# A change to a kernel

A Trainium2 kernel in Tile. Each change is traced through the code before it is run; then its result is given, and at the end why.

## The inputs

From the reference program:

~~~python
D_MODEL = 1024
BATCH = 1
SEQ = 512
DEPTH = 1
N_META = 16
D_RNN = 1280
RNN_BLOCK = 128
N_RNN_BLOCKS = D_RNN // RNN_BLOCK
RNN_CONV = 4
LRU_C = 8.0
RET_HEADS = 4
RET_DK = D_MODEL // RET_HEADS
RET_DV = 2 * RET_DK
RET_CHUNK = 128
ROPE_BASE = 10000.0
D_FF = 3 * D_MODEL
FFN_CONV = 3
EPS = 1e-6
IN_WIDTHS = (D_RNN, D_RNN, RET_HEADS * RET_DK, RET_HEADS * RET_DK,
             RET_HEADS * RET_DV, RET_HEADS * RET_DV, D_MODEL, D_MODEL)
D_IN = sum(IN_WIDTHS)
IN_SPLITS = tuple(sum(IN_WIDTHS[:i + 1]) for i in range(len(IN_WIDTHS) - 1))
kernel_name = 'hybrid_rglru_retention_convffn'
_drawn_inputs = setup_inputs
def setup_inputs(seed: int = 0) -> dict:
    key = jax.random.key(seed)
    ks = jax.random.split(key, 24)
    f32 = jnp.float32
    def nrm(k, shape, scale):
        return jax.random.normal(k, shape, f32) * scale
    u = jax.random.uniform(ks[10], (DEPTH, D_RNN), f32, 0.9, 0.999)
    a_base = u ** (1.0 / LRU_C)
    lru_lambda = jnp.log(a_base) - jnp.log1p(-a_base)
    return {
        'x': nrm(ks[0], (BATCH, SEQ, D_MODEL), 1.0),
        'meta_tokens': nrm(ks[1], (N_META, D_MODEL), 1.0),
        'norm_mix_g': 1.0 + nrm(ks[2], (DEPTH, D_MODEL), 0.01),
        'w_in': nrm(ks[3], (DEPTH, D_MODEL, D_IN), D_MODEL ** -0.5),
        'rnn_conv_w': nrm(ks[4], (DEPTH, RNN_CONV, D_RNN), RNN_CONV ** -0.5),
        'rnn_conv_b': nrm(ks[5], (DEPTH, D_RNN), 0.01),
        'rg_a_w': nrm(ks[6], (DEPTH, N_RNN_BLOCKS, RNN_BLOCK, RNN_BLOCK), RNN_BLOCK ** -0.5),
        'rg_a_b': nrm(ks[7], (DEPTH, D_RNN), 0.01),
        'rg_x_w': nrm(ks[8], (DEPTH, N_RNN_BLOCKS, RNN_BLOCK, RNN_BLOCK), RNN_BLOCK ** -0.5),
        'rg_x_b': nrm(ks[9], (DEPTH, D_RNN), 0.01),
        'lru_lambda': lru_lambda,
        'w_branch_rnn': nrm(ks[11], (DEPTH, D_RNN, D_MODEL), D_RNN ** -0.5),
        'w_branch_ret': nrm(ks[12], (DEPTH, RET_HEADS * RET_DV, D_MODEL), (RET_HEADS * RET_DV) ** -0.5),
        'w_out': nrm(ks[13], (DEPTH, D_MODEL, D_MODEL), D_MODEL ** -0.5),
        'norm_ffn_g': 1.0 + nrm(ks[14], (DEPTH, D_MODEL), 0.01),
        'w_up': nrm(ks[15], (DEPTH, D_MODEL, 2 * D_FF), D_MODEL ** -0.5),
        'ffn_conv_w': nrm(ks[16], (DEPTH, FFN_CONV, 2 * D_FF), FFN_CONV ** -0.5),
        'ffn_conv_b': nrm(ks[17], (DEPTH, 2 * D_FF), 0.01),
        'w_down': nrm(ks[18], (DEPTH, D_FF, D_MODEL), D_FF ** -0.5),
        'norm_final_g': 1.0 + nrm(ks[19], (D_MODEL,), 0.01),
    }
def setup_inputs(seed=0):
    import zlib
    import numpy as np
    out = dict(_drawn_inputs(seed))
    spreads = {}
    factors = {'norm_mix_g': 7.023,
     'rnn_conv_b': 3.202,
     'rg_a_b': 40.959,
     'rg_x_b': 33.898,
     'norm_ffn_g': 34.042,
     'ffn_conv_b': 33.389,
     'norm_final_g': 32.203}
    for name, (base, spread) in spreads.items():
        noise = np.random.default_rng([zlib.crc32(name.encode()), seed]).standard_normal(out[name].shape)
        drawn = base * np.exp(spread * noise) if base else spread * noise
        out[name] = __import__('jax').numpy.asarray(drawn.astype(out[name].dtype))
    for name, factor in factors.items():
        out[name] = (out[name] * factor).astype(out[name].dtype)
    return out
~~~

## The kernel

This version passes the check below.

~~~python
from contextlib import ExitStack
import concourse.bass as bass
import concourse.tile as tile
from concourse import mybir
from concourse.masks import make_identity
from concourse._compat import with_exitstack
F32 = mybir.dt.float32
F16 = mybir.dt.float16
AF = mybir.ActivationFunctionType
ORDERED = {mybir.EngineType.PE, mybir.EngineType.Activation, mybir.EngineType.DVE}
ALU = mybir.AluOpType
P = 128
T = 528
NM = 16
SEQ = 512
D = 1024
KD = D // P
DR = 1280
NR = DR // P
HEADS = 4
DFF = 3072
KF = DFF // P
T0 = NM - 2
TQ = T - T0
EPS = 1e-6
SW = 2.0 ** 8
S_XN = 4.0
S_XR = 4.0
S_QK = 4.0
S_S = 1.0
S_V = 4.0
S_OA = 1.0
S_OB = 4.0
S_MX = 1.0
S_X2 = 1.0
S_ACT = 2.0 ** -4
JB = [(b * P, min(P, T - b * P)) for b in range(5)]
I0 = [max(T0, j0) for j0, _ in JB]
SOFF = [0]
for _i0 in I0:
    SOFF.append(SOFF[-1] + T - _i0)
SC = SOFF[-1]
@with_exitstack
def hybrid_block_kernel(ctx, tc, x, meta, norm_mix_g, w_in, conv_w, conv_b, rg_a_w, rg_a_b,
                        rg_x_w, rg_x_b, lam, w_brnn, w_bret, w_out, norm_ffn_g, w_up,
                        fconv_w, fconv_b, w_down, norm_final_g, rope_t, decay_t, out):
    nc = tc.nc
    const = ctx.enter_context(tc.tile_pool(name="const", bufs=1))
    big = ctx.enter_context(tc.tile_pool(name="big", bufs=11))
    wraw = ctx.enter_context(tc.tile_pool(name="wraw", bufs=2))
    wsp = ctx.enter_context(tc.tile_pool(name="wsp", bufs=5))
    work = ctx.enter_context(tc.tile_pool(name="work", bufs=8))
    small = ctx.enter_context(tc.tile_pool(name="small", bufs=4))
    psum_scope = ExitStack()
    psum = psum_scope.enter_context(tc.tile_pool(name="psum", bufs=4, space=bass.MemoryType.PSUM))
    def bigt(shape, dtype, name):
        return big.tile(shape, dtype, name=name, tag="big")
    def wtile(name):
        return work.tile([P, T], F32, name=name, tag="w")
    def acc(name):
        return psum.tile([P, 2, 512], F32, name=name, tag="acc")
    def split(hi, lo, src, s):
        nc.scalar.activation(hi, src, AF.Copy, scale=s)
        nc.vector.scalar_tensor_tensor(lo, src, s, hi, op0=ALU.mult, op1=ALU.subtract)
    last_load = [None]
    def load(dst, src):
        if last_load[0] is None:
            last_load[0] = nc.sync.dma_start(dst, src)
        else:
            with tc.issue_after(last_load[0].ins):
                last_load[0] = nc.sync.dma_start(dst, src)
    def kmaj(w, k0, nk, c0, ncol):
        return w[k0 * P:(k0 + nk) * P, c0:c0 + ncol].rearrange("(k p) c -> p k c", p=P)
    units = []
    def unit(nk, ncol, parts):
        units.append((nk, ncol, parts))
        return len(units) - 1
    o_ur, o_ug, o_q, o_k, o_v, o_gr, o_ga, o_gb = 0, 1280, 2560, 3584, 4608, 6656, 8704, 9728
    u_ur = []
    for n in range(2):
        u_ur.append((unit(8, P, [(0, 0, kmaj(w_in, 0, 8, o_ur + P * n, P))]), 0))
    for i in range(1, 5):
        u = unit(8, 256, [(0, 0, kmaj(w_in, 0, 8, o_ur + 256 * i, 256))])
        u_ur += [(u, 0), (u, P)]
    u_q, u_k = [], []
    for h in range(HEADS):
        u_q.append(unit(8, 256, [(0, 0, kmaj(w_in, 0, 8, o_q + 256 * h, 256))]))
        u_k.append(unit(8, 256, [(0, 0, kmaj(w_in, 0, 8, o_k + 256 * h, 256))]))
    u_ug = [unit(8, 256, [(0, 0, kmaj(w_in, 0, 8, o_ug + 256 * i, 256))]) for i in range(5)]
    u_v, u_gr = {}, {}
    def add_v(h):
        u_v[h] = [unit(4, 512, [(0, 0, kmaj(w_in, 4 * a, 4, o_v + 512 * h, 512))]) for a in range(2)]
    def add_gr(h):
        u_gr[h] = [unit(8, 256, [(0, 0, kmaj(w_in, 0, 8, o_gr + 512 * h + 256 * a, 256))]) for a in range(2)]
    add_v(0)
    add_v(1)
    add_gr(0)
    add_v(2)
    add_gr(1)
    add_v(3)
    add_gr(2)
    add_gr(3)
    u_g, u_ba, u_bb = [], [], []
    for c in range(KD):
        u_g.append(unit(8, 256, [(0, 0, kmaj(w_in, 0, 8, o_ga + P * c, P)),
                                 (0, P, kmaj(w_in, 0, 8, o_gb + P * c, P))]))
        u_ba.append(unit(10, P, [(0, 0, kmaj(w_brnn, 0, 10, P * c, P))]))
        u_bb.append(unit(16, P, [(0, 0, kmaj(w_bret, 0, 16, P * c, P))]))
    u_out = [unit(2, 1024, [(0, 0, kmaj(w_out, 2 * a, 2, 0, 1024))]) for a in range(4)]
    u_up = []
    for j in range(12):
        u_up.append([unit(8, 256, [(0, 0, kmaj(w_up, 0, 8, a * DFF + 256 * j, 256))]) for a in range(2)])
    u_dn = [unit(2, 1024, [(0, 0, kmaj(w_down, 2 * a, 2, 0, 1024))]) for a in range(12)]
    wviews = []
    def unit_load(pieces=2):
        nk, ncol, parts = units[len(wviews)]
        raw = wraw.tile([P, 2048], F32, name="raw")
        wt = wsp.tile([P, 2, 2048], F16, name="wt")
        n = nk * ncol
        rv = raw[:, :n].rearrange("p (k c) -> p k c", k=nk)
        for k0, c0, ap in parts:
            load(rv[:, k0:k0 + ap.shape[1], c0:c0 + ap.shape[2]], ap)
        wviews.append([wt[:, a, :n].rearrange("p (k c) -> p k c", k=nk) for a in range(2)])
        hf = n // pieces
        def step(a):
            sl = slice(a * hf, (a + 1) * hf)
            return lambda: split(wt[:, 0, sl], wt[:, 1, sl], raw[:, sl], SW)
        return [step(a) for a in range(pieces)]
    def prefetch(upto):
        while len(wviews) < min(upto, len(units)):
            for step in unit_load():
                step()
    AHEAD = 3
    def get(u):
        prefetch(u + AHEAD)
        return wviews[u]
    eps_t = const.tile([P, 1], F32, name="eps_t")
    nc.vector.memset(eps_t, EPS)
    warm = const.tile([P, 1], F32, name="warm")
    nc.scalar.activation(warm, eps_t, AF.Sqrt)
    ident = const.tile([P, P], F32, name="ident")
    make_identity(nc, ident)
    ones = const.tile([P, P], F32, name="ones")
    nc.vector.memset(ones, 1.0)
    vt1 = const.tile([P, P], F32, name="vt1")
    vt2 = const.tile([P, 144], F32, name="vt2")
    xh = bigt([P, KD, T + 3], F16, "xh")
    xl = bigt([P, KD, T + 3], F16, "xl")
    nc.vector.memset(xh[:, :, 0:3], 0.0)
    nc.vector.memset(xl[:, :, 0:3], 0.0)
    gmix = bigt([P, D], F32, "gmix")
    def rms_scale(src, rows, name):
        junk = work.tile([P, D], F16, name="junk", tag="w")
        ss = small.tile([P, 1], F32, name="ss")
        nc.scalar.activation(junk[:rows], src, AF.Square, accum_out=ss[:rows])
        sd = small.tile([P, 1], F32, name="sd")
        nc.scalar.activation(sd[:rows], ss[:rows], AF.Sqrt, scale=1.0 / D, bias=eps_t[:rows])
        rs = small.tile([P, 1], F32, name="rs")
        nc.vector.reciprocal(rs[:rows], sd[:rows])
        return rs
    def norm_rows(src, rows, g_bc, xn):
        rs = rms_scale(src, rows, "n")
        for a in range(2):
            sl = slice(a * 512, (a + 1) * 512)
            nc.vector.scalar_tensor_tensor(xn[:rows, sl], src[:, sl], rs[:rows], g_bc[:rows, sl],
                                           op0=ALU.mult, op1=ALU.mult)
    def norm_transpose(rows, xhd, xld, s, xn):
        pt = acc("ptr")
        pv = pt.rearrange("p a (b c) -> p (a b) c", c=P)
        for a in range(2):
            for k in range(4 * a, 4 * a + 4):
                nc.tensor.transpose(pv[:, k, :rows], xn[:rows, k * P:(k + 1) * P], ident[:rows, :rows])
            sl = slice(4 * a, 4 * a + 4)
            split(xhd[:, sl], xld[:, sl], pv[:, sl, :rows], s)
    def norm_tile(src, rows, g_bc, xhd, xld, s, xn):
        norm_rows(src, rows, g_bc, xn)
        norm_transpose(rows, xhd, xld, s, xn)
    x2 = x.rearrange("o t d -> (o t) d")
    xin = []
    for i in range(2):
        xt = bigt([P, 2, D], F32, f"xin{i}")
        xin.append(xt)
    xmeta = bigt([P, D], F32, "xmeta")
    load(xin[0][:, 0], x2[0:P])
    load(gmix, norm_mix_g.partition_broadcast(P))
    load(xmeta[:NM], meta)
    load(xin[0][:, 1], x2[P:2 * P])
    wa_steps = unit_load()
    load(xin[1][:, 0], x2[2 * P:3 * P])
    wb_steps = unit_load()
    load(xin[1][:, 1], x2[3 * P:4 * P])
    xn_t = [bigt([P, 2, D], F32, f"xn{i}") for i in range(2)]
    def project(ps, wv, col, x_h, x_l, halves, nk, k0=0, start=True, stop=True):
        wh, wl = wv
        for k in range(nk):
            for a, (w_, x_) in enumerate(((wh, x_h), (wh, x_l), (wl, x_h))):
                for hf, (c0, n) in enumerate(halves):
                    nc.tensor.matmul(ps[:, hf, :n], w_[:, k, col:col + P], x_[:, k0 + k, c0:c0 + n],
                                     start=start and k == 0 and a == 0,
                                     stop=stop and k == nk - 1 and a == 2)
    XF = 3
    HR = [(0, 267), (264, 267)]
    HT = [(XF, 264), (XF + 264, 264)]
    HQ = [(XF + T0, 257), (XF + T0 + 257, 257)]
    def project_half(ps, wv, col, x_h, x_l, halves, hf):
        wh, wl = wv
        c0, n = halves[hf]
        for k in range(KD):
            for a, (w_, x_) in enumerate(((wh, x_h), (wh, x_l), (wl, x_h))):
                nc.tensor.matmul(ps[:, hf, :n], w_[:, k, col:col + P], x_[:, k, c0:c0 + n],
                                 start=k == 0 and a == 0, stop=k == KD - 1 and a == 2)
    early = {}
    def first_half(n):
        early[n] = ps = acc("ps")
        u, col = u_ur[n]
        project_half(ps, wviews[u], col, xh, xl, HR, 0)
    def xn_slot(i):
        return xn_t[(i + 1) % 2][:, ((i + 1) // 2) % 2]
    def first_rows(i):
        if i < 0:
            norm_rows(xmeta[:NM], NM, gmix, xn_t[0][:, 0])
        else:
            norm_rows(xin[i // 2][:, i % 2], P, gmix, xn_slot(i))
    def first_transpose(i):
        if i < 0:
            norm_transpose(NM, xh[:, :, 3:3 + NM], xl[:, :, 3:3 + NM], S_XN, xn_t[0][:, 0])
        else:
            c0 = 3 + NM + P * i
            norm_transpose(P, xh[:, :, c0:c0 + P], xl[:, :, c0:c0 + P], S_XN, xn_slot(i))
    with tc.manual_schedule(engines=ORDERED):
        first_rows(0)
        first_rows(-1)
        first_transpose(0)
        first_rows(1)
        first_transpose(-1)
        for step in wa_steps:
            step()
        first_transpose(1)
        first_rows(2)
        first_half(0)
        for step in wb_steps:
            step()
        first_transpose(2)
        first_rows(3)
        first_half(1)
        w1_steps = unit_load(4)
        for step in w1_steps[:2]:
            step()
        first_transpose(3)
        for step in w1_steps[2:]:
            step()
        first_half(2)
    v1 = work.tile([P, T], F32, name="v1", tag="w")
    v2 = work.tile([P, T], F32, name="v2", tag="w")
    nc.gpsimd.dma_start(v1[0:40, 0:P], conv_w.rearrange("j (n p) -> (j n) p", p=P))
    nc.gpsimd.dma_start(v1[40:50, 0:P], conv_b.rearrange("(n p) -> n p", p=P))
    nc.gpsimd.dma_start(v1[50:60, 0:P], rg_a_b.rearrange("(n p) -> n p", p=P))
    nc.gpsimd.dma_start(v1[60:70, 0:P], rg_x_b.rearrange("(n p) -> n p", p=P))
    nc.gpsimd.dma_start(v1[70:80, 0:P], lam.rearrange("(n p) -> n p", p=P))
    nc.gpsimd.dma_start(v1[80:128, 0:P], fconv_b.rearrange("(n p) -> n p", p=P))
    fcw = fconv_w.rearrange("j (n p) -> (j n) p", p=P)
    nc.gpsimd.dma_start(v2[:, 0:P], fcw[0:P])
    nc.gpsimd.dma_start(v2[0:16, P:2 * P], fcw[P:144])
    nc.gpsimd.dma_start(v2[16:24, P:2 * P], norm_ffn_g.rearrange("(n p) -> n p", p=P))
    pt = acc("ptr")
    nc.tensor.transpose(pt[:, 0, 0:P], v1[:, 0:P], ident)
    nc.tensor.transpose(pt[:, 0, P:2 * P], v2[:, 0:P], ident)
    nc.tensor.transpose(pt[:, 0, 2 * P:2 * P + 24], v2[0:24, P:2 * P], ident[0:24, 0:24])
    nc.vector.tensor_copy(vt1, pt[:, 0, 0:P])
    nc.vector.tensor_scalar_mul(vt2, pt[:, 0, P:P + 144], 1.0 / (SW * S_X2))
    gfT = const.tile([P, KD], F32, name="gfT")
    nc.vector.tensor_copy(gfT, pt[:, 0, 2 * P + 16:2 * P + 24])
    b_conv, b_a, b_x, b_ff = vt1[:, 40:50], vt1[:, 50:60], vt1[:, 60:70], vt1[:, 80:128]
    cwr = const.tile([P, 40], F32, name="cwr")
    nc.vector.tensor_scalar_mul(cwr, vt1[:, 0:40], 1.0 / (SW * S_XN))
    lv = vt1[:, 70:80]
    sp = const.tile([P, 8, NR], F32, name="sp")
    nc.vector.tensor_scalar(sp[:, 0], lv, -1.0, 0.0, op0=ALU.mult, op1=ALU.max)
    nc.scalar.activation(sp[:, 1], lv, AF.Abs)
    nc.scalar.activation(sp[:, 2], sp[:, 1], AF.Exp, scale=-1.0)
    nc.vector.tensor_scalar_add(sp[:, 3], sp[:, 2], 2.0)
    nc.vector.reciprocal(sp[:, 4], sp[:, 3])
    nc.vector.tensor_mul(sp[:, 4], sp[:, 4], sp[:, 2])
    nc.vector.tensor_mul(sp[:, 5], sp[:, 4], sp[:, 4])
    nc.vector.memset(sp[:, 6], 1.0 / 15.0)
    for m in (13, 11, 9, 7, 5, 3, 1):
        nc.vector.tensor_mul(sp[:, 6], sp[:, 6], sp[:, 5])
        nc.vector.tensor_scalar_add(sp[:, 6], sp[:, 6], 1.0 / m)
    nc.vector.tensor_mul(sp[:, 6], sp[:, 6], sp[:, 4])
    nc.vector.scalar_tensor_tensor(sp[:, 7], sp[:, 6], 2.0, sp[:, 0], op0=ALU.mult, op1=ALU.add)
    cneg = const.tile([P, NR], F32, name="cneg")
    cpos = const.tile([P, NR], F32, name="cpos")
    nc.vector.tensor_scalar_mul(cneg, sp[:, 7], -8.0)
    nc.vector.tensor_scalar_mul(cpos, sp[:, 7], 8.0)
    half_r = [bigt([P, 5, T], F32, f"r{i}") for i in range(2)]
    half_t = [bigt([P, 5, T], F32, f"t{i}") for i in range(2)]
    half_x = [bigt([P, 5, T], F32, f"xr{i}") for i in range(2)]
    def part(hv, n):
        return hv[n // 5][:, n % 5]
    gw = {}
    for nm, src in (("a", rg_a_w), ("x", rg_x_w)):
        raw = wraw.tile([P, 2048], F32, name="raw")
        wt = const.tile([P, 2, NR, P], F16, name="gw" + nm)
        rv = raw[:, :DR].rearrange("p (n j) -> p n j", n=NR)
        load(rv, src.rearrange("n i j -> i n j"))
        for a in range(2):
            sl = slice(5 * a, 5 * a + 5)
            split(wt[:, 0, sl], wt[:, 1, sl], rv[:, sl], SW)
        gw[nm] = wt
    xr_split = {}
    def rnn_conv(n):
        if n in early:
            ps = early.pop(n)
            u, col = u_ur[n]
            project_half(ps, wviews[u], col, xh, xl, HR, 1)
        else:
            ps = acc("ps")
            u, col = u_ur[n]
            project(ps, get(u), col, xh, xl, HR, KD)
        xr = part(half_x, n)
        xv = xr.rearrange("p (a b) -> p a b", a=2)
        nc.scalar.activation(xv, ps[:, :, 3:267], AF.Identity, scale=cwr[:, 30 + n:31 + n], bias=b_conv[:, n:n + 1])
        for j in (2, 1, 0):
            nc.vector.scalar_tensor_tensor(xv, ps[:, :, j:j + 264], cwr[:, 10 * j + n:10 * j + n + 1], xv,
                                           op0=ALU.mult, op1=ALU.add)
        xs = work.tile([P, 2, 1, T], F16, name="xs", tag="w")
        split(xs[:, 0, 0], xs[:, 1, 0], xr, S_XR)
        xr_split[n] = xs
    def rnn_gates(n):
        xs = xr_split.pop(n)
        xr = part(half_x, n)
        for nm, bias, dst in (("a", b_a, part(half_r, n)), ("x", b_x, None)):
            ps = acc("ps")
            wv = [gw[nm][:, a, n:n + 1] for a in range(2)]
            project(ps, wv, 0, xs[:, 0], xs[:, 1], [(0, 264), (264, 264)], 1)
            if dst is None:
                dst = wtile("gi")
            nc.scalar.activation(dst.rearrange("p (a b) -> p a b", a=2), ps[:, :, :264], AF.Sigmoid,
                                 scale=1.0 / (SW * S_XR), bias=bias[:, n:n + 1])
            if nm == "x":
                nc.vector.tensor_mul(xr, xr, dst)
    def rnn_decay(n):
        r, t = part(half_r, n), part(half_t, n)
        nc.scalar.activation(t, r, AF.Tanh, scale=cpos[:, n:n + 1])
        nc.scalar.activation(r, r, AF.Exp, scale=cneg[:, n:n + 1])
        a2 = wtile("a2")
        nc.vector.tensor_mul(a2, r, r)
        nc.vector.scalar_tensor_tensor(t, a2, 1.0, t, op0=ALU.add, op1=ALU.mult)
    def rnn_scan(n):
        r, t, xr = part(half_r, n), part(half_t, n), part(half_x, n)
        nc.scalar.activation(t, t, AF.Sqrt)
        nc.vector.tensor_mul(t, t, xr)
        nc.vector.tensor_tensor_scan(xr, r, t, 0.0, op0=ALU.mult, op1=ALU.add)
    for n in range(NR):
        rnn_conv(n)
        if n > 0:
            rnn_gates(n - 1)
    rope = bigt([P, 2, T], F32, "rope")
    nc.sync.dma_start(rope, rope_t.rearrange("a p t -> p a t"))
    qk = []
    def rotary(u, dst, halves, n, c0, s):
        wv = get(u)
        pp = []
        for m in range(2):
            ps = acc("ps")
            project(ps, wv, m * P, xh, xl, halves, KD)
            pp.append(ps)
        nh = n // 2
        cs = rope[:, 0, c0:c0 + n].rearrange("p (a b) -> p a b", a=2)
        sn = rope[:, 1, c0:c0 + n].rearrange("p (a b) -> p a b", a=2)
        for m in range(2):
            t1, t2 = wtile("t1"), wtile("t2")
            v1_ = t1[:, :n].rearrange("p (a b) -> p a b", a=2)
            v2_ = t2[:, :n].rearrange("p (a b) -> p a b", a=2)
            nc.vector.tensor_mul(v1_, pp[m][:, :, :nh], cs)
            nc.vector.tensor_mul(v2_, pp[1 - m][:, :, :nh], sn)
            nc.vector.tensor_tensor(t1[:, :n], t1[:, :n], t2[:, :n], op=ALU.subtract if m == 0 else ALU.add)
            split(dst[:, m, 0, :n], dst[:, m, 1, :n], t1[:, :n], s)
    for h in range(HEADS):
        t = bigt([P, 2, 2, 2, T], F16, f"qk{h}")
        qk.append(t)
        rotary(u_q[h], t[:, 0], HQ, TQ, T0, S_QK / (SW * S_XN))
        if h == 0:
            rnn_gates(NR - 1)
            for n in range(NR):
                rnn_decay(n)
        rotary(u_k[h], t[:, 1], HT, T, 0, S_QK / 16.0 / (SW * S_XN))
        if h == 1:
            for n in range(NR):
                rnn_scan(n)
    oah = bigt([P, NR, TQ], F16, "oah")
    oal = bigt([P, NR, TQ], F16, "oal")
    for n in range(NR):
        ps = acc("ps")
        project(ps, get(u_ug[n // 2]), (n % 2) * P, xh, xl, HQ, KD)
        g = wtile("g")
        nc.scalar.activation(g[:, :TQ].rearrange("p (a b) -> p a b", a=2), ps[:, :, :257], AF.Gelu_apprx_tanh,
                             scale=1.0 / (SW * S_XN))
        nc.vector.tensor_mul(g[:, :TQ], g[:, :TQ], part(half_x, n)[:, T0:])
        split(oah[:, n], oal[:, n], g[:, :TQ], S_OA)
    dec = bigt([P, HEADS, T + NM], F32, "dec")
    nc.sync.dma_start(dec, decay_t.rearrange("h p t -> p h t"))
    sc = []
    def scores(h):
        if h % 2 == 0:
            st2 = bigt([P, 2, 2, SC], F16, f"sc{h}")
            sc.extend([st2[:, 0], st2[:, 1]])
        st = sc[h]
        q, k = qk[h][:, 0], qk[h][:, 1]
        krep = work.tile([P, 2, 2, P], F16, name="krep", tag="w")
        for m in range(2):
            nc.vector.tensor_copy(krep[:, m].rearrange("p a (r t) -> p a r t", t=NM),
                                  k[:, m, :, None, T - NM:T].broadcast_to([P, 2, P // NM, NM]))
        def group(pieces):
            ps = acc("ps")
            for bank, b, c0, n in pieces:
                j0 = JB[b][0]
                i = 0
                for m in range(2):
                    for kk, qq in ((0, 0), (0, 1), (1, 0)):
                        kv = k[:, m, kk, j0:j0 + P] if b < 4 else krep[:, m, kk]
                        nc.tensor.matmul(ps[:, bank, :n], kv,
                                         q[:, m, qq, I0[b] - T0 + c0:I0[b] - T0 + c0 + n],
                                         start=i == 0, stop=i == 5)
                        i += 1
            for bank, b, c0, n in pieces:
                dc = I0[b] - JB[b][0] + c0 if b < 4 else T
                f = wtile("sf")
                nc.vector.scalar_tensor_tensor(f[:, :n], ps[:, bank, :n], S_S / (S_QK * S_QK),
                                               dec[:, h, dc:dc + n], op0=ALU.mult, op1=ALU.mult)
                o = SOFF[b] + c0
                split(st[:, 0, o:o + n], st[:, 1, o:o + n], f[:, :n], 1.0)
        group([(0, 0, 0, 257), (1, 0, 257, 257)])
        group([(0, 1, 0, T - I0[1]), (1, 2, 0, T - I0[2])])
        group([(0, 3, 0, T - I0[3]), (1, 4, 0, T - I0[4])])
    for h in range(HEADS):
        scores(h)
    xlast = const.tile([P, KD, 2, NM], F16, name="xlast")
    nc.vector.tensor_copy(xlast[:, :, 0], xh[:, :, XF + T - NM:XF + T])
    nc.vector.tensor_copy(xlast[:, :, 1], xl[:, :, XF + T - NM:XF + T])
    vv, oraw, rstd, ob = {}, {}, {}, {}
    def values(h):
        vt = bigt([P, 2, 5, 512], F16, f"v{h}")
        wa, wb = get(u_v[h][0]), get(u_v[h][1])
        for b, (j0, nb) in enumerate(JB):
            if b % 2 == 0:
                ps = acc("ps")
            pb = ps[:, b % 2]
            i = 0
            if b == 4:
                for r, wr in enumerate((wa, wb)):
                    for a in range(2):
                        for g in range(4):
                            m = 2 * NM if a == 0 else NM
                            xs = xlast[:, 4 * r + g].rearrange("p a t -> p (a t)")
                            nc.tensor.matmul(pb[32 * g:32 * g + m], xs[:, :m], wr[a][:, g],
                                             start=r == 0 and a == 0, stop=r == 1 and a == 1,
                                             tile_position=(0, 32 * g))
                split(vt[:, 0, b], vt[:, 1, b], pb, S_V / (SW * S_XN))
                continue
            for k in range(KD):
                w_h, w_l = (wa if k < 4 else wb)
                for x_, w_ in ((xh, w_h), (xh, w_l), (xl, w_h)):
                    nc.tensor.matmul(pb, x_[:, k, XF + j0:XF + j0 + nb], w_[:, k % 4], start=i == 0, stop=i == 23)
                    i += 1
            split(vt[:, 0, b], vt[:, 1, b], pb, S_V / (SW * S_XN))
        vv[h] = vt
    def retention_out(h):
        vt, st = vv.pop(h), sc[h]
        ot = bigt([P, 4, TQ], F32, f"or{h}")
        ssum = wtile("ssum")
        for d in range(4):
            ps = acc("ps")
            for hf in range(2):
                lo_i, hi_i = T0 + 257 * hf, T0 + 257 * (hf + 1)
                todo = []
                for b in range(5):
                    s0 = max(I0[b], lo_i)
                    if s0 < hi_i:
                        for va, sa in ((0, 0), (0, 1), (1, 0)):
                            todo.append((b, s0, va, sa))
                for i, (b, s0, va, sa) in enumerate(todo):
                    o = SOFF[b] + s0 - I0[b]
                    nc.tensor.matmul(ps[:, hf, s0 - lo_i:257], vt[:, va, b, d * P:(d + 1) * P],
                                     st[:, sa, o:o + hi_i - s0], start=i == 0, stop=i == len(todo) - 1)
            un = 1.0 / (S_V * S_S)
            pv = ps[:, :, :257]
            nc.vector.tensor_scalar_mul(ot[:, d].rearrange("p (a b) -> p a b", a=2), pv, un)
            sq = ssum if d == 0 else wtile("sq")
            nc.scalar.activation(sq[:, :TQ].rearrange("p (a b) -> p a b", a=2), pv, AF.Square, scale=un)
            if d > 0:
                nc.vector.tensor_add(ssum[:, :TQ], ssum[:, :TQ], sq[:, :TQ])
        oraw[h], rstd[h] = ot, ssum
    def head_norm(h):
        ssum = rstd[h]
        ps = acc("ps")
        for hf in range(2):
            nc.tensor.matmul(ps[:, hf, :257], ones, ssum[:, hf * 257:(hf + 1) * 257], start=True, stop=True)
        rt = work.tile([P, T], F32, name="rt", tag="rt", bufs=2)
        nc.scalar.activation(rt[:, :TQ].rearrange("p (a b) -> p a b", a=2), ps[:, :, :257], AF.Sqrt,
                             scale=1.0 / 512.0, bias=eps_t)
        nc.vector.reciprocal(rt[:, :TQ], rt[:, :TQ])
        rstd[h] = rt
    def gated(h):
        ot = oraw.pop(h)
        obt = bigt([P, 2, 4, TQ], F16, f"ob{h}")
        for d in range(4):
            ps = acc("ps")
            project(ps, get(u_gr[h][d // 2]), (d % 2) * P, xh, xl, HQ, KD)
            if d == 0:
                head_norm(h)
                rt = rstd.pop(h)
            nc.vector.tensor_mul(ot[:, d], ot[:, d], rt[:, :TQ])
            g = wtile("g")
            nc.scalar.activation(g[:, :TQ].rearrange("p (a b) -> p a b", a=2), ps[:, :, :257], AF.Silu,
                                 scale=1.0 / (SW * S_XN))
            nc.vector.tensor_mul(g[:, :TQ], g[:, :TQ], ot[:, d])
            split(obt[:, 0, d], obt[:, 1, d], g[:, :TQ], S_OB)
        ob[h] = obt
    values(0)
    values(1)
    retention_out(0)
    gated(0)
    values(2)
    retention_out(1)
    gated(1)
    values(3)
    retention_out(2)
    gated(2)
    retention_out(3)
    gated(3)
    mx = [bigt([P, 4, 2, TQ], F16, f"mx{i}") for i in range(2)]
    HH = [(0, 257), (257, 257)]
    for c in range(KD):
        wg = get(u_g[c])
        sg = []
        for m in range(2):
            ps = acc("ps")
            project(ps, wg, m * P, xh, xl, HQ, KD)
            s = wtile("sg")
            nc.scalar.activation(s[:, :TQ].rearrange("p (a b) -> p a b", a=2), ps[:, :, :257], AF.Sigmoid,
                                 scale=1.0 / (SW * S_XN))
            sg.append(s[:, :TQ].rearrange("p (a b) -> p a b", a=2))
        ps = acc("ps")
        project(ps, get(u_ba[c]), 0, oah, oal, HH, NR)
        nc.vector.scalar_tensor_tensor(sg[0], ps[:, :, :257], 1.0 / (SW * S_OA), sg[0], op0=ALU.mult, op1=ALU.mult)
        ps = acc("ps")
        wb = get(u_bb[c])
        for h in range(HEADS):
            wv = [w_[:, 4 * h:4 * h + 4] for w_ in wb]
            project(ps, wv, 0, ob[h][:, 0], ob[h][:, 1], HH, 4, start=h == 0, stop=h == HEADS - 1)
        nc.vector.scalar_tensor_tensor(sg[1], ps[:, :, :257], 1.0 / (SW * S_OB), sg[1], op0=ALU.mult, op1=ALU.mult)
        nc.vector.tensor_add(sg[0], sg[0], sg[1])
        mv = [mx[c // 4][:, c % 4, a].rearrange("p (a b) -> p a b", a=2) for a in range(2)]
        split(mv[0], mv[1], sg[0], S_MX)
    x2h = bigt([P, KD, TQ], F16, "x2h")
    x2l = bigt([P, KD, TQ], F16, "x2l")
    gffn = bigt([P, 2, D], F32, "gffn")
    nc.sync.dma_start(gffn[:, 0], norm_ffn_g.partition_broadcast(P))
    nc.sync.dma_start(gffn[:, 1], norm_final_g.partition_broadcast(P))
    h2p = [bigt([P, 2, D], F32, f"h2{i}") for i in range(2)]
    h2 = [h2p[i // 2][:, i % 2] for i in range(4)]
    for i in range(4):
        nc.sync.dma_start(h2[i], x2[i * P:(i + 1) * P])
    halo_x = bigt([P, D], F32, "halo_x")
    nc.sync.dma_start(halo_x[0:2], meta[NM - 2:NM])
    wo = [get(u) for u in u_out]
    def halo_norm():
        ps = acc("ps")
        for c in range(KD):
            nc.tensor.transpose(ps[:, 1, 2 * c:2 * c + 2], halo_x[0:2, c * P:(c + 1) * P], ident[0:2, 0:2])
        for c in range(KD):
            pv = ps[:, 0, 4 * c:4 * c + 4]
            for k in range(KD):
                mk = mx[k // 4][:, k % 4]
                w_h, w_l = wo[k // 2]
                cs = slice(c * P, (c + 1) * P)
                nc.tensor.matmul(pv, w_h[:, k % 2, cs], mk[:, :, 0:2], start=k == 0, stop=False)
                nc.tensor.matmul(pv[:, 0:2], w_l[:, k % 2, cs], mk[:, 0, 0:2], start=False, stop=k == KD - 1)
        hs = small.tile([P, 4, KD, 2], F32, name="hs", bufs=1)
        po = ps[:, 0, :4 * KD].rearrange("p (c a t) -> p c a t", a=2, t=2)
        nc.vector.tensor_copy(hs[:, 0], ps[:, 1, :2 * KD].rearrange("p (c t) -> p c t", t=2))
        for a in range(2):
            nc.vector.scalar_tensor_tensor(hs[:, 0], po[:, :, a], 1.0 / (SW * S_MX), hs[:, 0],
                                           op0=ALU.mult, op1=ALU.add)
        nc.vector.tensor_mul(hs[:, 1], hs[:, 0], hs[:, 0])
        return hs
    def halo_finish(hs):
        ps = acc("ps")
        nc.tensor.matmul(ps[:, 0, :2 * KD], ones, hs[:, 1].rearrange("p c t -> p (c t)"), start=True, stop=True)
        ss = small.tile([P, 3, 2], F32, name="hss", bufs=1)
        nc.vector.reduce_sum(ss[:, 0], ps[:, 0, :2 * KD].rearrange("p (c t) -> p t c", t=2),
                             axis=mybir.AxisListType.X)
        nc.scalar.activation(ss[:, 1], ss[:, 0], AF.Sqrt, scale=1.0 / D, bias=eps_t)
        nc.vector.reciprocal(ss[:, 2], ss[:, 1])
        for t in range(2):
            nc.vector.scalar_tensor_tensor(hs[:, 2, :, t], hs[:, 0, :, t], ss[:, 2, t:t + 1], gfT,
                                           op0=ALU.mult, op1=ALU.mult)
        split(x2h[:, :, 0:2], x2l[:, :, 0:2], hs[:, 2], S_X2)
    def out_proj(i):
        ps = acc("ps")
        c0 = 2 + P * i
        for n in range(2):
            j = 0
            for k in range(KD):
                w_h, w_l = wo[k // 2]
                mk = mx[k // 4][:, k % 4]
                for a, w_ in ((0, w_h), (0, w_l), (1, w_h)):
                    nc.tensor.matmul(ps[:, n], mk[:, a, c0:c0 + P], w_[:, k % 2, n * 512:(n + 1) * 512],
                                     start=j == 0, stop=j == 23)
                    j += 1
        hv = h2[i].rearrange("p (a b) -> p a b", a=2)
        nc.vector.scalar_tensor_tensor(hv, ps, 1.0 / (SW * S_MX), hv, op0=ALU.mult, op1=ALU.add)
        xn = xn2_t[i // 2][:, i % 2]
        with tc.high_priority():
            norm_rows(h2[i], P, gffn[:, 0], xn)
        return xn
    def out_norm(i, xn):
        c0 = 2 + P * i
        norm_transpose(P, x2h[:, :, c0:c0 + P], x2l[:, :, c0:c0 + P], S_X2, xn)
    xn2_t = [bigt([P, 2, D], F32, f"xo{i}") for i in range(2)]
    xns = [out_proj(0)]
    hs = halo_norm()
    for i in range(1, 4):
        xns.append(out_proj(i))
        out_norm(i - 1, xns[i - 1])
        if i == 1:
            halo_finish(hs)
    HU = [(0, 258), (256, 258)]
    acts = []
    early = {}
    for ch, (wv, col) in enumerate(((get(u_up[0][0]), 0), (wviews[u_up[0][0]], P), (get(u_up[0][1]), 0))):
        early[ch if ch < 2 else KF] = ps = acc("ps")
        project_half(ps, wv, col, x2h, x2l, HU, 0)
    with tc.high_priority():
        out_norm(3, xns[3])
    def up_conv(wv, col, ch):
        if ch in early:
            ps = early.pop(ch)
            project_half(ps, wv, col, x2h, x2l, HU, 1)
        else:
            ps = acc("ps")
            project(ps, wv, col, x2h, x2l, HU, KD)
        cv = work.tile([P, T], F32, name="cv", tag="w")
        vv_ = cv[:, :SEQ].rearrange("p (a b) -> p a b", a=2)
        nc.scalar.activation(vv_, ps[:, :, 2:258], AF.Identity, scale=vt2[:, 96 + ch:97 + ch], bias=b_ff[:, ch:ch + 1])
        for j in (1, 0):
            nc.vector.scalar_tensor_tensor(vv_, ps[:, :, j:j + 256], vt2[:, 48 * j + ch:48 * j + ch + 1], vv_,
                                           op0=ALU.mult, op1=ALU.add)
        return cv
    for j in range(12):
        wg, wu = get(u_up[j][0]), get(u_up[j][1])
        gates = []
        for m in range(2):
            cv = up_conv(wg, m * P, 2 * j + m)
            nc.scalar.activation(cv[:, :SEQ], cv[:, :SEQ], AF.Gelu_apprx_tanh)
            gates.append(cv)
        for m in range(2):
            f = 2 * j + m
            if f % 5 == 0:
                acts.append(bigt([P, 2, 5, SEQ], F16, f"act{f}"))
            cv = up_conv(wu, m * P, KF + f)
            nc.vector.tensor_mul(cv[:, :SEQ], cv[:, :SEQ], gates[m][:, :SEQ])
            split(acts[-1][:, 0, f % 5], acts[-1][:, 1, f % 5], cv[:, :SEQ], S_ACT)
    psum_scope.close()
    psum = ctx.enter_context(tc.tile_pool(name="psum_d", bufs=8, space=bass.MemoryType.PSUM, reuse_waits="tile"))
    pd = [[psum.tile([P, 512], F32, name="pd", tag="pd") for _ in range(2)] for _ in range(4)]
    def down(tt, k, only=None):
        w_h, w_l = wviews[u_dn[k // 2]]
        a = acts[k // 5]
        for va, w_ in ((0, w_h), (0, w_l), (1, w_h)):
            for n in (range(2) if only is None else (only,)):
                nc.tensor.matmul(pd[tt][n], a[:, va, k % 5, tt * P:(tt + 1) * P],
                                 w_[:, k % 2, n * 512:(n + 1) * 512],
                                 start=k == 0 and va == 0 and w_ is w_h, stop=k == KF - 1 and va == 1)
    KT = 18
    for k in range(KT):
        get(u_dn[k // 2])
        for tt in range(4):
            down(tt, k)
    for k in range(KT, KF):
        get(u_dn[k // 2])
    o2 = out.rearrange("o t d -> (o t) d")
    inv_d = 1.0 / D
    for tt in range(4):
        last = tt == 3
        for n in range(2):
            for k in range(KT, KF):
                down(tt, k, n)
            ht = h2[tt]
            sl = slice(n * 512, (n + 1) * 512)
            nc.vector.scalar_tensor_tensor(ht[:, sl], pd[tt][n], 1.0 / (SW * S_ACT), ht[:, sl],
                                           op0=ALU.mult, op1=ALU.add)
            junk = work.tile([P, 512], F32, name="junk", tag="w")
            ss = small.tile([P, 1], F32, name=f"ss{n}")
            nc.scalar.activation(junk, ht[:, sl], AF.Square, accum_out=ss)
            if n == 0:
                part0 = small.tile([P, 1], F32, name="part0")
                nc.vector.tensor_scalar(part0, ss, inv_d, EPS, op0=ALU.mult, op1=ALU.add)
        sd = small.tile([P, 1], F32, name="sd")
        nc.scalar.activation(sd, ss, AF.Sqrt, scale=inv_d, bias=part0)
        rs = small.tile([P, 1], F32, name="rs")
        nc.vector.reciprocal(rs, sd)
        for n in range(2):
            sl = slice(n * 512, (n + 1) * 512)
            nc.vector.scalar_tensor_tensor(h2[tt][:, sl], h2[tt][:, sl], rs, gffn[:, 1, sl],
                                           op0=ALU.mult, op1=ALU.mult)
            if last:
                nc.sync.dma_start(o2[tt * P:(tt + 1) * P, sl], h2[tt][:, sl])
        if not last:
            nc.sync.dma_start(o2[tt * P:(tt + 1) * P], h2[tt])
_INS = ['x', 'meta_tokens', 'norm_mix_g', 'w_in', 'rnn_conv_w', 'rnn_conv_b', 'rg_a_w', 'rg_a_b',
        'rg_x_w', 'rg_x_b', 'lru_lambda', 'w_branch_rnn', 'w_branch_ret', 'w_out', 'norm_ffn_g',
        'w_up', 'ffn_conv_w', 'ffn_conv_b', 'w_down', 'norm_final_g']
def _tables():
    import numpy as np
    half = P
    f = np.float32
    inv = (f(1.0) / (f(10000.0) ** np.linspace(0.0, 1.0, half, dtype=f))).astype(f)
    ang = (np.arange(T, dtype=f)[:, None] * inv[None, :]).astype(f)
    rope = np.stack([np.cos(ang.astype(np.float64)).T, np.sin(ang.astype(np.float64)).T]).astype(f)
    logg = np.log1p(-(2.0 ** (-5.0 - np.arange(HEADS))))
    c = np.arange(T)[None, :] - np.arange(P)[:, None]
    c = np.concatenate([c, np.arange(NM)[None, :] - (np.arange(P) % NM)[:, None]], axis=1)
    dec = np.stack([np.where(c >= 0, np.exp(logg[h] * np.maximum(c, 0)), 0.0) for h in range(HEADS)]).astype(f)
    return np.ascontiguousarray(rope), np.ascontiguousarray(dec)
def kernel(**inputs):
    import numpy as np
    import concourse.bacc as bacc
    from concourse.bass_utils import run_bass_kernel_spmd
    nc = bacc.Bacc("TRN2", target_bir_lowering=False, num_devices=1)
    arrays, args = {}, []
    def add(name, a):
        a = np.ascontiguousarray(a)
        arrays[name] = a
        args.append(nc.dram_tensor(name, a.shape, mybir.dt.from_np(a.dtype), kind="ExternalInput").ap())
    for name in _INS:
        a = np.asarray(inputs[name])
        if name not in ('x', 'meta_tokens', 'norm_final_g'):
            a = a[0]
        add(f"in_{name}", a)
    rope, dec = _tables()
    add("rope", rope)
    add("decay", dec)
    args.append(nc.dram_tensor("out", (1, SEQ, D), F32, kind="ExternalOutput").ap())
    with tile.TileContext(nc) as tc:
        hybrid_block_kernel(tc, *args)
    r = run_bass_kernel_spmd(nc, [arrays], core_ids=[0])
    return r.results[0]["out"]
~~~

## The check

Each version is built for the chip and then run in the instruction-level simulator with its race detector on. The run must end, and the outputs must be finite and agree with the reference within bounds. A version can fail by a data race, a semaphore race, a deadlock, NaN or inf, wrong values, a read of memory that it has not written, or a refusal by the build. The simulator fills memory that was never written with NaN and refuses most reads of bytes that still belong to an earlier tile. Tile gives a tile its slot at its first write; tiles of one tag take their slots in the order in which the code first writes them, while other ready work may be reordered; a deadlock over slots is found when the kernel is built.

## Change 1, to the kernel above

~~~diff
--- before.py
+++ after.py
@@ -52,7 +52,10 @@
     work = ctx.enter_context(tc.tile_pool(name="work", bufs=8))
     small = ctx.enter_context(tc.tile_pool(name="small", bufs=4))
     psum_scope = ExitStack()
-    psum = psum_scope.enter_context(tc.tile_pool(name="psum", bufs=4, space=bass.MemoryType.PSUM))
+    psum = psum_scope.enter_context(tc.tile_pool(name="psum", bufs=3, space=bass.MemoryType.PSUM))
+    psum1 = psum_scope.enter_context(tc.tile_pool(name="psum1", bufs=2, space=bass.MemoryType.PSUM))
+    def bank(name):
+        return psum1.tile([P, 512], F32, name=name, tag="bank")
     def bigt(shape, dtype, name):
         return big.tile(shape, dtype, name=name, tag="big")
     def wtile(name):
@@ -165,13 +168,13 @@
             nc.vector.scalar_tensor_tensor(xn[:rows, sl], src[:, sl], rs[:rows], g_bc[:rows, sl],
                                            op0=ALU.mult, op1=ALU.mult)
     def norm_transpose(rows, xhd, xld, s, xn):
-        pt = acc("ptr")
-        pv = pt.rearrange("p a (b c) -> p (a b) c", c=P)
         for a in range(2):
-            for k in range(4 * a, 4 * a + 4):
-                nc.tensor.transpose(pv[:, k, :rows], xn[:rows, k * P:(k + 1) * P], ident[:rows, :rows])
+            pv = bank("ptr").rearrange("p (b c) -> p b c", c=P)
+            for k in range(4):
+                c0 = (4 * a + k) * P
+                nc.tensor.transpose(pv[:, k, :rows], xn[:rows, c0:c0 + P], ident[:rows, :rows])
             sl = slice(4 * a, 4 * a + 4)
-            split(xhd[:, sl], xld[:, sl], pv[:, sl, :rows], s)
+            split(xhd[:, sl], xld[:, sl], pv[:, :, :rows], s)
     def norm_tile(src, rows, g_bc, xhd, xld, s, xn):
         norm_rows(src, rows, g_bc, xn)
         norm_transpose(rows, xhd, xld, s, xn)
@@ -443,9 +446,7 @@
         vt = bigt([P, 2, 5, 512], F16, f"v{h}")
         wa, wb = get(u_v[h][0]), get(u_v[h][1])
         for b, (j0, nb) in enumerate(JB):
-            if b % 2 == 0:
-                ps = acc("ps")
-            pb = ps[:, b % 2]
+            pb = bank("pv")
             i = 0
             if b == 4:
                 for r, wr in enumerate((wa, wb)):
~~~

### Trace

1. The diff, in order:
   - Hunk 1a: pool `psum` drops from `bufs=4` to `bufs=3`. Its one tag is `acc`, and each tile is `[P, 2, 512]` F32, two banks.
   - Hunk 1b: new pool `psum1`, `bufs=2`, tag `bank`, tile `[P, 512]` F32, one bank. It is entered on `psum_scope`.
   - Hunk 2: `norm_transpose` takes two `bank` tiles named `ptr`, one per `a`, instead of one `acc` tile. Transpose targets become `pv[:, k, :rows]` with k in 0..3, sources become `c0 = (4 * a + k) * P`, and the split reads `pv[:, :, :rows]`.
   - Hunk 3: `values` takes one `bank` tile `pv` per row block b, instead of half an `acc` tile per block.

2. Bank total. `acc`: 3 x 2 = 6 banks. `bank`: 2 x 1 = 2 banks. The sum is 8, which equals the 8 banks per partition that the Trainium skill's PSUM page gives. `psum_scope.close()` closes both pools before `psum_d` takes 8 one-bank tiles. Space fits.

3. Hunk 2 indices. For a=0 the sources are columns 0, 128, 256, 384; for a=1 they are 512, 640, 768, 896. The targets are 128-column fields 0..3 of one tile, 4 x 512 bytes = 2048 bytes, one bank exactly. The split reads `[P, 4, rows]` and writes `xhd[:, sl]`, which is `[P, 4, rows]`. For the meta rows, rows=16: each transpose writes 16 columns of its field and only `:rows` is read back. All 128 partitions are written because the source column block is 128 wide. Each tile is written in full before its read, so shapes and values match the earlier form.

4. Slots of `bank` in `norm_transpose`. Half a=0 takes slot 0 and half a=1 slot 1. The next call's a=0 waits for the split readers of the earlier a=0. Those readers need only `ptr` and a scale, and follow it in the ordered region. In `first_transpose(0)` PE issues four transposes, then four; ACT and DVE drain both. `first_transpose(-1)` then reuses the slots. No later tile is needed to free an earlier one, so this tag makes progress.

5. Hunk 3. `pb = bank("pv")` runs for b=0..4. For b=0..3, 24 matmuls fill 128 x 512 with `start=i == 0` and `stop=i == 23`, and `split` reads all of `pb`. For b=4, `pb[32 * g:32 * g + m]` with m=32 at a=0 writes all four quadrants; `start=r == 0 and a == 0` covers each quadrant separately. At a=1, m=16 adds to part of each quadrant. The four column tiles share row tile 0, so the page's row-tile warning does not apply. All 128 partitions are written before the split. The old form put b=4 alone in half 0 of a fresh tile; the geometry here is the same. The two slots alternate across 0, 1, 0, 1, 0, with each release depending only on its own split. This closes.

6. Now hunk 1a: which `acc` tiles are live together when only three slots exist? In the first manual schedule, `acc` is no longer used by the transposes, only by `first_half`:
   `early[n] = ps = acc("ps")`, followed by `project_half(..., HR, 0)`.
   Trips: `first_half(0)` first writes its tile, slot 0. `first_half(1)` takes slot 1. `first_half(2)` takes slot 2. Nothing reads these tiles within the region, and only half 0 is filled, so all three stay live.

7. When is slot 0 freed? The remaining accessors of `early[0]` are in `rnn_conv(0)`: `ps = early.pop(n)`, then `project_half(..., HR, 1)`, then
   `nc.scalar.activation(xv, ps[:, :, 3:267], AF.Identity, scale=cwr[:, 30 + n:31 + n], bias=b_conv[:, n:n + 1])`
   and three `scalar_tensor_tensor` reads scaled by `cwr`. A release depends on all accessors, so slot 0 opens only after these. Tiles `early[1]` and `early[2]` are released likewise by `rnn_conv(1)` and `rnn_conv(2)`.

8. Where do `cwr` and `b_conv` come from? Between the schedule and `rnn_conv` stands
   `pt = acc("ptr")`, first written by `nc.tensor.transpose(pt[:, 0, 0:P], v1[:, 0:P], ident)`,
   then `nc.vector.tensor_copy(vt1, pt[:, 0, 0:P])`, `b_conv = vt1[:, 40:50]`, and `nc.vector.tensor_scalar_mul(cwr, vt1[:, 0:40], ...)`. The diff leaves this `pt` on tag `acc`. It is the fourth `acc` tile in first-write order, after `early[0..2]`.

9. Is there a cycle? `pt` needs one of three slots. The slots belong to `early[0]`, `early[1]` and `early[2]`. Each release needs an activation that reads `cwr` and `b_conv`. Both need `vt1`, which needs the copy out of `pt`, whose first write needs the slot. The loop is closed: pt -> slot -> `rnn_conv(n)` reads -> `cwr` -> `vt1` -> pt.

10. Could reordering break it? Could `pt` be written before `early[2]`? Tiles of one tag are first written in code order, and the three `first_half` calls precede `pt` inside a region ordered on PE, Activation and DVE. The gpsimd loads of `v1` and `v2` may come at any time, but they do not supply a PSUM slot. Could an early tile be released after its first half only? Its second-half matmuls and readers are accessors of the same tile, so no. With four slots in the prior code, one slot was left for `pt`: the transposes' `acc` tiles were consumed by their own splits and returned, and `early` held three. The count 3 + 1 = 4 shows the fourth was needed.

11. Later places, briefly. `rotary` holds two `acc` tiles, within three. `head_norm` inside `gated` adds one to the open projection: two. The merge loop frees each tile by its own reader. `halo_norm` and `out_proj` need one each. Before `up_conv`, `early` holds three again, but `out_norm(3)` now uses `bank`, and channels 0, 1 and KF consume the held tiles using `vt2` and `b_ff`, already ready. `up_conv(KF+1)` allocates after channel 0 is drained. No second cycle is visible.

12. Weighing. Steps 2 to 5 and 11 close: space, indices, start flags and the new one-bank tiles hold. Step 9 does not close: three half-finished `acc` tiles occupy every slot while the tile that would free them waits for one. It depends on no timing and is met when slots are assigned at build, ahead of any run. The forecast is a deadlock over slots of tag `acc`.

Verdict before the run: it deadlocks (chance of passing: 3 in 100).

### Result

The version deadlocked.

~~~text
DeadlockException: Deadlock detected!
Tile ptr_337 (needed by I-338, InstMatmult from kernel.py::269) is waiting for a slot of tag 'acc' of pool 'psum' (bufs=3); all of that tag's slots are held by ps_198, ps_250, ps_300.
Tile wt_925 (needed by I-927, InstActivation from kernel.py::66) is waiting for a slot of tag 'wt' (without tag= or offset=, a tile's tag is its name) of pool 'wsp' (bufs=5); all of that tag's slots are held by wt_276, wt_527, wt_534, wt_615, wt_770.
Tile raw_1268 (needed by I-1270, InstDMACopy from kernel.py::74) is waiting for a slot of tag 'raw' (without tag= or offset=, a tile's tag is its name) of pool 'wraw' (bufs=2); all of that tag's slots are held by raw_1081, raw_924.
If the tiles on a line above must be live at the same time, raise bufs= for their tag or give some of them another tag.
  line 747, in kernel: with tile.TileContext(nc) as tc:
~~~

## Trying a fix

Step 9 found this cycle: ptr_337 waits for one of the three `acc` slots held by ps_198, ps_250 and ps_300, the `early` tiles. Its 280 columns fit one bank, so `bank` should supply its slot. `bufs=4` would exceed eight banks.

~~~diff
--- before.py
+++ after.py
@@ -266,5 +266,5 @@
     nc.gpsimd.dma_start(v2[0:16, P:2 * P], fcw[P:144])
     nc.gpsimd.dma_start(v2[16:24, P:2 * P], norm_ffn_g.rearrange("(n p) -> n p", p=P))
-    pt = acc("ptr")
+    pt = bank("ptr").rearrange("p (a c) -> p a c", a=1)
     nc.tensor.transpose(pt[:, 0, 0:P], v1[:, 0:P], ident)
     nc.tensor.transpose(pt[:, 0, P:2 * P], v2[:, 0:P], ident)
~~~

The `bank` tiles before `pt` are drained by their own splits, so `pt` gets a slot while three `early` tiles keep `acc`. Then `cwr` and `vt1` become ready and `rnn_conv` frees them. The view keeps every `pt[:, 0, ...]` index valid, and the total stays at eight banks. The risks are the size-one axis in the rearrange and a later slot cycle hidden by this one; step 11 counts at most three live `acc` tiles. Chance of passing: 90 in 100.

The patched version passed the check.

The pass confirms that the cycle is gone and that the size-one view builds. The patched version was not run on a chip. The patch cures the fault: `pt` now takes a slot whose earlier tiles are drained by their own splits. Both pools and the one-bank tiles of the change stay, and no part of it is given up. `pt` now takes turns with the other `bank` tiles for two slots. The printed lines show no other place to mend. Hunks 2 and 3 ran only together, so neither is proven alone.

## Why change 1 failed

The decisive rule comes from the check's description and the message: a tile takes its slot at its first write, and one of its tag's slots must then be free of earlier tiles. In the original kernel the same `pt` lines stood, protected by `bufs=4`: three early tiles plus this one. The `wt` and `raw` lines of the message are likely knock-on waits, since stalled matmuls keep weight tiles alive and those keep raw tiles alive.

On a chip. The build stops while the instructions are being ordered, so no program exists and nothing reaches a chip.

The trace in hindsight. The forecast was right. Step 9 decided it, and steps 6 to 8 supplied the count of three held tiles plus a fourth. Step 3's "Each tile is written in full before its read" is too broad: the meta call writes only 16 of the 128 columns of each field, and it is safe because only those 16 are read. The trace did not foresee the `wsp` and `wraw` waits that the message adds. The pass of the patched version supports the slot and value arguments of steps 2 to 5 and 11, since it keeps three `acc` slots and two `bank` slots.

To carry over. When a change lowers `bufs` for a tag or adds tiles to it, find where the tiles still live fill all its slots, and check whether the last accesses of every one of them depend on another tile of that tag first written after them.
